# A change to a kernel

A Trainium2 kernel in raw Bass. Each change is traced through the code before it is run; then its result is given, and at the end why.

## The inputs

From the reference program:

~~~python
D_MODEL = 1024
BATCH = 1
SEQ = 256
DEPTH = 1
DEC_BATCH = 8
DEC_SEQ = 1
PAST_LEN = 2048
PAGE_SIZE = 128
N_META = 16
D_POOL = D_MODEL // 2
N_POOL_GROUPS = 4
POOL_GROUP = D_POOL // N_POOL_GROUPS
POOL_WINDOWS = (2, 4, 8, 16)
POOL_BUF = max(POOL_WINDOWS) - 1
D_CONV = D_MODEL // 2
CONV_WIDTH = 3
CONV_BUF = CONV_WIDTH - 1
D_IN_PROJ = D_POOL + 3 * D_CONV + 2 * D_MODEL
N_EXPERTS = 32
TOP_K = 4
D_FF = D_MODEL
SWIGLU_LIMIT = 7.0
SWIGLU_ALPHA = 1.702
MOE_BLOCK = 128
RMS_EPS = 1e-5
kernel_name = 'hybrid_pool_shortconv_moe_step'
_drawn_inputs = setup_inputs
def setup_inputs(seed: int = 0) -> dict:
    key = jax.random.key(seed)
    ks = jax.random.split(key, 24)
    n = jax.random.normal
    f32 = jnp.float32
    return {
        'x_prompt': n(ks[0], (BATCH, SEQ, D_MODEL), f32),
        'x_sample': n(ks[1], (DEC_BATCH, DEC_SEQ, D_MODEL), f32),
        'state_pool': n(ks[2], (DEPTH, DEC_BATCH, POOL_BUF, D_POOL), f32),
        'state_conv': n(ks[3], (DEPTH, DEC_BATCH, CONV_BUF, D_CONV), f32),
        'meta_tokens': n(ks[4], (N_META, D_MODEL), f32),
        'g_mix': 1.0 + 0.01 * n(ks[5], (DEPTH, D_MODEL), f32),
        'w_in': n(ks[6], (DEPTH, D_MODEL, D_IN_PROJ), f32) * D_MODEL ** -0.5,
        'w_pool_grp': n(ks[7], (DEPTH, N_POOL_GROUPS, POOL_GROUP, POOL_GROUP), f32) * POOL_GROUP ** -0.5,
        'pool_scale': 1.0 + 0.02 * n(ks[8], (DEPTH, D_POOL), f32),
        'w_pool_up': n(ks[9], (DEPTH, D_POOL, D_MODEL), f32) * D_POOL ** -0.5,
        'w_conv': n(ks[10], (DEPTH, CONV_WIDTH, D_CONV), f32) * CONV_WIDTH ** -0.5,
        'w_conv_out': n(ks[11], (DEPTH, D_CONV, D_MODEL), f32) * D_CONV ** -0.5,
        'w_o': n(ks[12], (DEPTH, D_MODEL, D_MODEL), f32) * D_MODEL ** -0.5,
        'g_ffn': 1.0 + 0.01 * n(ks[13], (DEPTH, D_MODEL), f32),
        'w_router': n(ks[14], (DEPTH, D_MODEL, N_EXPERTS), f32) * D_MODEL ** -0.5,
        'b_router': 0.01 * n(ks[15], (DEPTH, N_EXPERTS), f32),
        'w_gu': n(ks[16], (DEPTH, N_EXPERTS, D_MODEL, 2 * D_FF), f32) * D_MODEL ** -0.5,
        'b_gu': 0.01 * n(ks[17], (DEPTH, N_EXPERTS, 2 * D_FF), f32),
        'w_down': n(ks[18], (DEPTH, N_EXPERTS, D_FF, D_MODEL), f32) * D_FF ** -0.5,
        'b_down': 0.01 * n(ks[19], (DEPTH, N_EXPERTS, D_MODEL), f32),
        'g_final': 1.0 + 0.01 * n(ks[20], (D_MODEL,), f32),
    }
def setup_inputs(seed=0):
    import zlib
    import numpy as np
    out = dict(_drawn_inputs(seed))
    spreads = {}
    factors = {'b_gu': 8.0, 'b_down': 8.0, 'g_final': 5.868}
    for name, (base, spread) in spreads.items():
        noise = np.random.default_rng([zlib.crc32(name.encode()), seed]).standard_normal(out[name].shape)
        drawn = base * np.exp(spread * noise) if base else spread * noise
        out[name] = __import__('jax').numpy.asarray(drawn.astype(out[name].dtype))
    for name, factor in factors.items():
        out[name] = (out[name] * factor).astype(out[name].dtype)
    return out
~~~

## The kernel

This version passes the check below. Parts that the changes do not touch are left out, as marked.

~~~python
from contextlib import ExitStack
import concourse.bass as bass
from concourse import mybir
ALU = mybir.AluOpType
ACT = mybir.ActivationFunctionType
AXX = mybir.AxisListType.X
F32 = mybir.dt.float32
F32R = mybir.dt.float32r
BF16 = mybir.dt.bfloat16
I32 = mybir.dt.int32
U32 = mybir.dt.uint32
P = 128
D = 1024
KT = D // P
HALF = 512
CH = HALF // P
META, PROMPT, SAMPLE = 16, 256, 8
TOK = PROMPT + SAMPLE
COLS = META + TOK
NT = 3
WINDOWS = (2, 4, 8, 16)
PBUF, CBUF, CW = 15, 2, 3
E, TOPK = 32, 4
SLOTS = 64
ROUNDS = -(-TOK // SLOTS)
ITEMS = ROUNDS * E
LIMIT, ALPHA, EPS = 7.0, 1.702, 1e-5
PARTS_AT = (0, 32, 64)
ORDER = (2, 0, 1)
BD_AT = (32, 64, 96)
AHEAD = 4
HALVED = 5
WIN_SLOTS = 6
LAST_BANKS = (6, 0, 2)
# ... lines 35 to 41 stand in the diff
RANK_BANKS = (6, 4, 0)
COUNT_BANK = 7
TURN_BANKS = ((5, 6), (7, 0))
def build(nc, x_prompt, x_sample, state_pool, state_conv, meta_tokens, g_mix, w_in, w_pool_grp, pool_scale,
          w_pool_up, w_conv, w_conv_out, w_o, g_ffn, w_router, b_router, w_gu, b_gu, w_down, b_down, g_final,
          y_prompt, y_sample, new_pool_prompt, new_conv_prompt, new_pool_sample, new_conv_sample):
    with ExitStack() as ctx:
        def sb(name, shape, dt=F32):
            return ctx.enter_context(nc.sbuf_tensor(name, shape, dt))
        def sem(name):
            return ctx.enter_context(nc.semaphore(name))
        with nc.sbuf_tensor("win_low", [P, WIN_SLOTS, 2 * D], F32R) as win_low, \
                nc.sbuf_tensor("win_high", [P, 2, 2 * D], F32R) as win_high, \
                nc.sbuf_tensor("h_high", [P, KT, COLS], F32R) as h_high, \
                nc.sbuf_tensor("values", [P, 10880 - KT * COLS], F32), \
                nc.sbuf_tensor("cb_high", [P, CH, TOK], F32R) as cb_high, \
                nc.sbuf_tensor("pa_low", [P, CH, TOK], F32R) as pa_low, \
                nc.sbuf_tensor("cb_low", [P, CH, TOK], F32R) as cb_low, \
                nc.sbuf_tensor("between", [P, 14336 - 10880 - 3 * CH * TOK], F32), \
                nc.sbuf_tensor("pa_high", [P, CH, TOK], F32R) as pa_high, \
                nc.sbuf_tensor("end_of_ring", [P, 8 * 2 * D - 14336 - CH * TOK], F32), \
                nc.sbuf_tensor("h_low", [P, KT, COLS], F32R) as h_low, \
                nc.sbuf_tensor("rest_of_half", [P, CH * D - KT * COLS], F32), \
                nc.sbuf_tensor("pool_low", [P, CH, D], F32R) as pool_low:
            pass
        with nc.sbuf_tensor("first_slots", [P, 4, 2 * D], F32), \
                nc.sbuf_tensor("wo_high_1", [P, KT, HALF], F32R) as wo_high_1, \
                nc.sbuf_tensor("wo_low_1", [P, KT, HALF], F32R) as wo_low_1, \
                nc.sbuf_tensor("second_slots", [P, 7, 2 * D], F32), \
                nc.sbuf_tensor("m_low", [P, KT, PROMPT], F32R) as m_low, \
                nc.sbuf_tensor("wo_low_0", [P, KT, HALF], F32R) as wo_low_0, \
                nc.sbuf_tensor("wo_high_0", [P, KT, HALF], F32R) as wo_high_0:
            pass
        gu_ring = sb("gu_ring", [P, 2 * KT, 2 * D])
        down_ring = sb("down_ring", [P, KT, D])
        Y = sb("Y", [P, NT, D])
        with nc.sbuf_tensor("m_high", [P, 7, HALF], F32R) as m_high:
            pass
        XP = sb("XP", [P, 7, D], BF16)
        work = sb("work", [P, 2112])
        table = sb("table", [P, ITEMS + 2, 2 * NT])
        bias_gu = sb("bias_gu", [P, E, 2, CH, 2])
        ident = sb("ident", [P, P])
        slot_no = sb("slot_no", [P, 2 * SLOTS])
        pick = sb("pick", [P, NT, SLOTS], BF16)
        pick_first = sb("pick_first", [P, SLOTS])
        first_scale = sb("first_scale", [P, 1])
        pick_twice = sb("pick_twice", [P, NT, 2 * SLOTS])
        XgT = sb("XgT", [P, KT, SLOTS])
# ... lines 91 to 93 left out
        spread = sb("spread", [P, NT, P], F32R)
        spread_last = sb("spread_last", [P, NT, P], F32R)
        slot_gate = sb("slot_gate", [P, 1])
        slot_gate_last = sb("slot_gate_last", [P, 1])
        actT = sb("actT", [P, CH, 2, SLOTS])
# ... lines 99 to 104 stand in the diff
        cur = sb("cur", [P, NT])
        cur_back = sb("cur_back", [P, 2 * NT])
        stat = sb("stat", [P, 4, NT])
        more_sb = sb("more_sb", [P, 1], I32)
        PS = ctx.enter_context(nc.psum_tensor("PS", [P, 8, HALF], F32))
        hgu = work[:, 0:1024]
        sig = work[:, 1024:1536]
# ... lines 112 to 119 stand in the diff
        down_last = gu_ring[:, 0:4, :].rearrange("p s (k n) -> p (s k) n", k=2)
        g_fin_all = gu_ring[:, 4, 0:D]
        low = gu_ring[:, KT:2 * KT, :].rearrange("p k n -> p (k n)")
        uT = low[:, 2240:3360].rearrange("p (k t) -> p k t", t=COLS)
        cT = low[:, 3360:4480].rearrange("p (k t) -> p k t", t=COLS)
        bT = low[:, 4480:5536].rearrange("p (k t) -> p k t", t=TOK)
        cvT = low[:, 5536:6656].rearrange("p (k t) -> p k t", t=COLS)
        gatesT = low[:, 6656:10880].rearrange("p (k t) -> p k t", t=TOK)
        pmT = low[:, 10880:11936].rearrange("p (k t) -> p k t", t=TOK)
        paT = low[:, 11936:12992].rearrange("p (k t) -> p k t", t=TOK)
        cbT = low[:, 12992:14048].rearrange("p (k t) -> p k t", t=TOK)
        mT = low[:, 14336:16384].rearrange("p (k t) -> p k t", t=PROMPT)
        mT_samp = sb("mT_samp", [P, KT, SAMPLE])
        below = sb("below", [P, P])
        bgu_rows = low[:, 6656:6656 + HALF]
        pool_rows = low[0:SAMPLE * PBUF, 8704:9216]
        conv_rows = low[0:SAMPLE * CBUF, 9216:9728]
        param_rows = low[0:16, 9728:9856]
        g_mix_row = work[0:1, 0:D]
        one_row = work[0:1, D:D + P]
# ... lines 140 to 142 left out
        done_mark = sb("done_mark", [P, 1])
        eps = sb("eps", [P, 1])
        samp_second = sb("samp_second", [SAMPLE, D], BF16)
        XN1 = low[:, 10880:13952].rearrange("p (t n) -> p t n", t=NT)
        samp_stage = work[0:SAMPLE, 0:D]
        wr = sb("wr", [P, KT, E])
        br_all = sb("br_all", [P, E])
        bdown_rows = [Y[at:at + E, 2, :] for at in BD_AT]
        GT = [work[at:at + E, 1536:1536 + P] for at in BD_AT]
        rests = {(2, 0): rest_high[:], (2, 1): rest_low[:],
# ... lines 153 to 156 left out
        def route(where, n):
            at = taken[where]
# ... lines 159 to 161 left out
        ones = sb("ones", [P, P], BF16)
# ... lines 163 to 211 left out
        third_part = sem("third_part")
# ... lines 213 to 218 left out
        z_done = sem("z_done")
        z_kept = sem("z_kept")
        cv_done = sem("cv_done")
# ... lines 222 to 227 stand in the diff
        pa_ready = sem("pa_ready")
        branches = sem("branches")
        up_rounded = sem("up_rounded")
# ... lines 231 to 265 left out
        stored = sem("stored")
# ... lines 267 to 297 left out
        def h_pieces(h):
            return [h[:, 4 * q:4 * q + 4, META + P * t:META + P * t + P] for t in range(2) for q in range(2)] + \
                [h[:, :, COLS - SAMPLE:COLS], h[:, :, 0:META]]
        def turned_pieces():
# ... lines 302 to 307 stand in the diff
            elif n < 16:
                pe.wait_ge(cv_done, n - 11)
            else:
                pe.wait_ge(z_kept, n - 3)
        @block.sync
        def _(sp):
            sp.dma_start(g_mix_row, g_mix).then_inc(gmix_landed, 16)
            sp.dma_start(Y[:, 0, :], x_prompt[0, 0:P, :]).then_inc(x_landed[0], 16)
            def load_rows():
                for c in range(CH):
                    sp.dma_start(bgu_rows[E * c:E * c + E, :], b_gu[0, :, HALF * c:HALF * c + HALF]
# ... lines 319 to 335 left out
            def load_wo(h):
                sp.dma_start(wo_half[h], w_o[0].rearrange("(k p) n -> p k n", p=P)[:, :, HALF * h:HALF * h + HALF]
# ... lines 338 to 457 left out
            for t in range(2):
                sp.wait_ge(fin, t + 1)
                sp.dma_start(y_prompt[0, t * P:(t + 1) * P, :], Y[:, t, :]).then_inc(stored, 16)
            sp.wait_ge(fin, 3)
            sp.dma_start(y_sample[:, 0, :], Y[0:SAMPLE, 2, :]).then_inc(stored, 16)
            sp.wait_ge(stored, 16 * 9)
        @block.gpsimd
        def _(pool):
            nc.gpsimd.memset(ident[:], 0.0).then_inc(consts, 1)
# ... lines 467 to 487 left out
        def _(act):
            act.dma_start(Y[:, 1, :], x_prompt[0, P:2 * P, :]).then_inc(x_landed[1], 16)
            act.dma_start(Y[0:SAMPLE, 2, :], x_sample[:, 0, :]).then_inc(x_landed[2], 16)
            act.dma_start(Y[SAMPLE:SAMPLE + META, 2, :], meta_tokens).then_inc(x_landed[2], 16)
# ... lines 492 to 496 left out
            for t in range(NT):
                rows = slice(0, P if t < 2 else SAMPLE + META)
# ... lines 499 to 505 left out
            def round_half(half):
                act.wait_ge(win_landed[0], 16)
                nc.scalar.activation(by_chunk(win_high[:, 0, :], half), by_chunk(gu_ring[:, 0, :], half),
                                     ACT.Copy).then_inc(win_rounded, 1)
            def round_block(b):
# ... lines 511 to 513 left out
                nc.scalar.activation(win_high[:, b % 2, :], gu_ring[:, b % WIN_SLOTS, :],
                                     ACT.Copy).then_inc(win_rounded, 1)
            def round_up(half):
                act.wait_ge(up_landed, 16)
                nc.scalar.activation(pool_high[:, 2 * half:2 * half + 2, :], pool_up[:, 2 * half:2 * half + 2, :],
                                     ACT.Copy).then_inc(up_rounded, 1)
            def round_convout(half):
                act.wait_ge(convout_landed[half], 16)
# ... lines 522 to 530 stand in the diff
            for n, (high, turned) in enumerate(zip(h_pieces(h_high), turned_pieces())):
                act.wait_ge(x_turned, min(n + 1, 5))
                nc.scalar.activation(high, turned, ACT.Copy).then_inc(h_rounded, 1)
            round_half(1)
            round_block(1)
            act.dma_start(grp, w_pool_grp[0].rearrange("g c d -> c g d")).then_inc(grp_landed, 16)
            act.dma_start(new_pool_sample[0, :, 0:PBUF - 1, :], state_pool[0, :, 1:PBUF, :]).then_inc(stored, 16)
            act.dma_start(new_conv_sample[0, :, 0:CBUF - 1, :], state_conv[0, :, 1:CBUF, :]).then_inc(stored, 16)
            for b in range(NCHUNK // 2):
# ... lines 540 to 545 left out
                if b == 12:
                    round_up(0)
                    act.wait_ge(pa_ready, 4)
                    nc.scalar.activation(pa_high[:], paT, ACT.Copy).then_inc(pa_rounded, 1)
                if b == 13:
                    round_up(1)
                    nc.scalar.activation(cb_high[:], cbT, ACT.Copy).then_inc(cb_rounded, 1)
                if b == 15:
                    round_convout(1)
                if b == 4:
                    act.dma_start(wr[:].rearrange("p (m r) e -> p m r e", r=2),
                                  w_router[0].rearrange("(m p r) e -> p m r e", p=P, r=2)).then_inc(late_landed, 16)
# ... lines 558 to 576 stand in the diff
                nc.scalar.activation(wo_high[h][:, 4 * j:4 * j + 4, :], wo_half[h][:, 4 * j:4 * j + 4, :],
                                     ACT.Copy).then_inc(wo_rounded, 1)
            def round_m(k):
                act.wait_ge(summed, k + 1)
                nc.scalar.activation(m_high_of(k), mT[:, k, :].rearrange("p (t n) -> p t n", t=2),
                                     ACT.Copy).then_inc(m_rounded, 1)
# ... lines 583 to 586 left out
            round_m(1)
            round_wo(1, 0)
            round_m(2)
            round_m(3)
# ... lines 591 to 597 stand in the diff
                                     ACT.Copy).then_inc(samp_staged, 1)
            def root(n, t, squares):
                rows = slice(0, P if t < 2 else SAMPLE)
                sum_squares(t, rows, squares)
                act.wait_ge(meaned, n)
                nc.scalar.activation(stat[:, 2, t:t + 1], stat[:, 1, t:t + 1], ACT.Sqrt).then_inc(rooted, 1)
            def half_squares(n, t, h):
# ... lines 605 to 607 left out
                nc.scalar.activation(junk[rows, 0:HALF], Y[rows, t, HALF * h:HALF * h + HALF], ACT.Square,
# ... lines 609 to 614 left out
            def part(n, t, h):
                rows = slice(0, P if t < 2 else SAMPLE)
                cols = slice(HALF * h, HALF * h + HALF)
                dst = XP[:, t, cols] if t < 2 else XP[0:SAMPLE, 6, cols]
                nc.scalar.activation(dst, Y[rows, t, cols], ACT.Copy, scale=stat[rows, 3, t:t + 1]
                                     ).then_inc(first_part, 1)
            def next_part(n, t, h):
                rows = slice(0, P if t < 2 else SAMPLE)
                cols = slice(HALF * h, HALF * h + HALF)
                dst = XP[:, 2 + t, cols] if t < 2 else XP[PARTS_AT[1]:PARTS_AT[1] + SAMPLE, 6, cols]
                nc.scalar.activation(dst, rests[(t, h)][rows, :], ACT.Copy).then_inc(second_part, 1)
            def keep_turned(n, t, h):
                act.wait_ge(x2_turned, n + 1)
                if t < 2:
                    nc.scalar.activation(x2T[:, CH * h:CH * h + CH, P * t:P * t + P],
                                         PS[:, TURN_BANKS[t][h], :].rearrange("p (k t) -> p k t", k=CH),
                                         ACT.Copy).then_inc(x2_kept, 1)
                else:
                    nc.scalar.activation(x2T[:, :, 2 * P:TOK],
                                         PS[:, 4, 0:KT * SAMPLE].rearrange("p (k t) -> p k t", k=KT),
                                         ACT.Copy).then_inc(x2_kept, 1)
# ... lines 636 to 674 left out
            def back(i, way=spread, gate=slot_gate, bank=4):
                act.wait_ge(spread_turned, i + 1)
                nc.scalar.activation(way[:].rearrange("p t s -> p (t s)"), PS[:, bank, 0:NT * P],
                                     ACT.Copy).then_inc(spread_ready, 1)
                nc.scalar.activation(gate[:], PS[:, bank, NT * P:NT * P + 1], ACT.Copy).then_inc(spread_ready, 1)
            def high(i, gate=slot_gate, bank=4):
                act.wait_ge(down_used, 4 * i + 4)
                act.wait_ge(spread_ready, 2 * i + 2)
                nc.scalar.activation(y_high[:], PS[:, bank, :], ACT.Copy, scale=gate[:]).then_inc(high_ready, 1)
            def sigmoid(i):
                act.wait_ge(g_ready, i + 1)
                nc.scalar.activation(sig, hgu[:, 0:HALF], ACT.Sigmoid, scale=ALPHA).then_inc(sig_ready, 1)
            def keep_gate(i, first, before=0):
# ... lines 688 to 691 left out
                    act.wait_ge(act_ready, before + 1)
                nc.scalar.activation(hgu[:, 0:HALF], PS[:, 0, :], ACT.Copy).then_inc(gate_kept, 1)
                if not first:
                    back(before)
# ... lines 696 to 707 stand in the diff
            with act.Fori(0, more * E + (E - 3)) as m:
                item(m + 2, m + 1)
            last, before = more * E + (E - 1), more * E + (E - 2)
# ... lines 711 to 721 left out
        def _(pe):
            mm = nc.tensor.matmul
            pe.wait_ge(gmix_landed, 16)
            pe.wait_ge(dve, 1)
            for h in range(2):
                last = mm(PS[:, h, :], one_row, g_mix_row[:, HALF * h:HALF * h + HALF], start=True, stop=True)
            last.then_inc(gmix_spread, 1)
            pe.wait_ge(consts, 8)
            def warm(n):
                for _ in range(n):
                    mm(PS[:, 2, 0:P], ident[:], ident[:], start=True, stop=True)
            warm(WARM[0])
            for t in range(NT):
                pe.wait_ge(normed, 1 + t)
                rows = P if t < 2 else SAMPLE + META
                for k in range(KT):
                    out = PS[:, 4 + 2 * t + k // 4, P * (k % 4):P * (k % 4) + P] if t < 2 else \
                        PS[:, 3, rows * k:rows * k + rows]
                    last = nc.tensor.transpose(out, XN1[0:rows, t, P * k:P * k + P], ident[0:rows, 0:rows])
# ... lines 741 to 743 left out
            def turn_small_rows():
                pe.wait_ge(rows_landed, 144)
                nc.tensor.transpose(PS[:, 4, 8:24], param_rows, ident[0:16, 0:16])
                by_r = gffn_rows.rearrange("m (p r) -> m r p", r=2)
                for q in range(2):
                    last = nc.tensor.transpose(PS[:, 4, 24:32].rearrange("p (m r) -> p r m", r=2)[:, q, :], by_r[:, q, :],
                                               ident[0:CH, 0:CH])
                last.then_inc(rows_turned, 1)
                for j in range(CH):
                    last = nc.tensor.transpose(PS[:, 5, P * j:P * j + P],
                                               bgu_rows.rearrange("e (p j) -> e j p", j=CH)[:, j, :], ident[:])
                last.then_inc(rows_turned, 1)
                n = SAMPLE * PBUF
                for c in range(CH):
                    last = nc.tensor.transpose(PS[:, 6, n * c:n * c + n], pool_rows[:, P * c:P * c + P], ident[0:n, 0:n])
                last.then_inc(rows_turned, 1)
                n = SAMPLE * CBUF
                for c in range(CH):
# ... lines 762 to 768 stand in the diff
                if n >= 4:
                    z_evacuated(pe, n - 4)
                w_high, w_low = (part.rearrange("p (k n) -> p k n", k=KT)
                                 for part in (win_high[:, b % 2, :], win_low[:, b % WIN_SLOTS, :]))
                parts = ((w_high, h_high), (w_high, h_low), (w_low, h_high))
                def product(k, part, first, final):
                    w, h = parts[part]
                    return mm(PS[:, n % 4, 0:COLS - lo], w[:, k, P * (n % 2):P * (n % 2) + P], h[:, k, lo:COLS],
# ... lines 777 to 784 left out
                else:
                    pe.wait_ge(win_ready, b + 2)
                    for k in range(KT):
# ... lines 788 to 806 stand in the diff
                        mm(PS[:, 4 + g, 0:TOK], grp[:, g, :], pmT[:, g, :], start=True, stop=True
                           ).then_inc(grp_done, 1)
            def branch(n, m, of, weights, values):
                parts = tuple(zip(weights, values))
                for k in range(CH):
                    for part, (w, x) in enumerate(parts):
                        last = mm(PS[:, 4 + n % 4, 0:TOK], of(w, k, m), x[:, k, :],
# ... lines 814 to 833 left out
            def out_highs(t, h, ks=range(KT)):
                for k in ks:
                    pe.wait_ge(wo_rounded, 2 * h + k // 4 + 1)
                    pe.wait_ge(m_rounded, k + 1)
                    mm(PS[:, 2 * t + h, :], m_high_of(k)[:, t, :], wo_high[h][:, k, :], start=(k == 0), stop=False)
                    pe.wait_ge(m_split, k + 1)
                    last = mm(PS[:, 2 * t + h, :], m_low[:, k, P * t:P * t + P], wo_high[h][:, k, :],
                              start=False, stop=False)
                return last
            def out_lows(t, h, ks=range(KT)):
                for k in ks:
                    pe.wait_ge(wo_split, 2 * h + k // 4 + 1)
                    last = mm(PS[:, 2 * t + h, :], m_high_of(k)[:, t, :], wo_low[h][:, k, :], start=False,
# ... lines 847 to 853 left out
            def turn_samples():
                for k in range(KT):
                    last = nc.tensor.transpose(PS[:, 4, SAMPLE * k:SAMPLE * k + SAMPLE], by_row(SAMPLE, 2, k),
                                               ident[0:SAMPLE, 0:SAMPLE])
                last.then_inc(x2_turned, 1)
            def turn_rows(t, h):
                for k in range(CH):
                    last = nc.tensor.transpose(PS[:, TURN_BANKS[t][h], P * k:P * k + P], by_row(P, t, CH * h + k),
                                               ident[:])
                last.then_inc(x2_turned, 1)
            def route_rows(t, ks=range(KT)):
                rows = P if t < 2 else SAMPLE
                for k in ks:
                    last = mm(PS[0:rows, LOGIT_BANKS[t], E * t:E * t + E], x2T[:, k, P * t:P * t + rows], wr[:, k, :],
                              start=(k == 0), stop=(k == KT - 1))
                if ks[-1] == KT - 1:
# ... lines 870 to 878 stand in the diff
            for h in range(2):
                pe.wait_ge(wo_landed[h], 16)
            for k in range(KT):
                for q in range(4):
                    last = mm(PS[32 * q:32 * q + SAMPLE, 4, 0:256], mT_samp[:, k, :],
# ... lines 884 to 914 left out
            count(0, ones[:], 2, True, False)
            count(0, below_small[:], 0, False, True).then_inc(ranks, 1)
            count(1, ones[:], 2, True, False)
            count(1, ones[:], 0, False, False)
# ... lines 919 to 925 stand in the diff
                m, q = divmod(k, 2)
                for n, (part, t) in enumerate(parts):
                    last = mm(PS[:, 5, SLOTS * k:SLOTS * k + SLOTS],
                              XP[:, part, 2 * P * m:2 * P * m + 2 * P].rearrange("t (p r) -> t r p", r=2)[:, q, :],
                              pick[:, t, :], start=(first and n == 0), stop=(final and n == len(parts) - 1))
                return last
            pe.wait_ge(third_part, 4)
            pe.wait_ge(pick_early, 2)
            for k in range(KT):
                gather_parts(k, ((0, 0), (2, 0), (4, 0), (6, 2)), k == 0, False)
            pe.wait_ge(mask_ready, 3)
            count(1, below_small[:], 1, False, True).then_inc(ranks, 1)
# ... lines 938 to 950 stand in the diff
                    rows = P if t < 2 else SAMPLE
                    last = nc.tensor.transpose(PS[0:E, 4, P * t:P * t + rows], G[0:rows, t, :], ident[0:rows, 0:rows])
                last.then_inc(gt_turned, 1)
# ... lines 954 to 957 left out
            def scatter(t, way=spread, bank=6, bias=False):
                halves = [(h, slice(SLOTS * h, SLOTS * h + SLOTS)) for h in range(2)]
                if bias:
                    for h, _ in halves:
                        mm(PS[:, bank + h, :], GT[t], bdown_rows[t][:, HALF * h:HALF * h + HALF],
                           start=True, stop=False)
                for h, rows in halves:
                    mm(PS[:, bank + h, :], way[rows, t, :], y_high[rows, :], start=not bias, stop=False)
                for h, rows in halves:
                    last = mm(PS[:, bank + h, :], way[rows, t, :], y_low[rows, :], start=False, stop=True)
# ... lines 968 to 973 left out
            def gate_up(i, u, landed, two_before, bias=None):
                pe.wait_ge(xg_ready, i + 1)
                for k in range(KT):
# ... lines 977 to 980 left out
                    for b in range(2):
                        for h in range(2):
                            last = mm(PS[SLOTS * h:SLOTS * h + SLOTS, b, :], XgT[:, k, :],
# ... lines 984 to 1035 left out
            pe.wait_ge(third_part, 6)
# ... lines 1037 to 1065 left out
        def _(v):
            tt, ts, stt = nc.vector.tensor_tensor, nc.vector.tensor_scalar, nc.vector.scalar_tensor_tensor
# ... lines 1068 to 1093 left out
            def rstd(n, tiles):
                ts(stat[:, 1, tiles], stat[:, 0, tiles], 1.0 / D, EPS, ALU.mult, ALU.add).then_inc(meaned, 1)
# ... lines 1096 to 1098 left out
            for t in range(NT):
# ... lines 1100 to 1104 left out
                stt(XN1[rows, t, :], Y[rows, t, :], stat[rows, 3, t:t + 1], g_mix_all[rows, :], ALU.mult,
                    ALU.mult).then_inc(normed, 1)
# ... lines 1107 to 1112 left out
            def low_block(b):
                v.wait_ge(win_rounded, b + 1)
                tt(win_low[:, b % WIN_SLOTS, :], gu_ring[:, b % WIN_SLOTS, :],
                   win_high[:, b % 2, :].bitcast(F32), ALU.subtract).then_inc(win_ready, 1)
            for n, (turned, high, rest) in enumerate(zip(turned_pieces(), h_pieces(h_high), h_pieces(h_low))):
                v.wait_ge(h_rounded, n + 1 if n < 4 else 6)
                tt(rest, turned, high.bitcast(F32), ALU.subtract).then_inc(h_ready, 1)
# ... lines 1120 to 1122 left out
            def up_rest(half):
                v.wait_ge(up_rounded, half + 1)
                rows = slice(2 * half, 2 * half + 2)
                tt(pool_low[:, rows, :], pool_up[:, rows, :], pool_high[:, rows, :].bitcast(F32), ALU.subtract
                   ).then_inc(up_split, 1)
            def convout_rest(half):
                v.wait_ge(convout_rounded, half + 1)
                tt(conv_low[:, half, :], conv_out[:, half, :], conv_high[:, half, :].bitcast(F32), ALU.subtract
                   ).then_inc(convout_split, 1)
            end = META + PROMPT
            def pooling(g, w):
                src, span, bufs = uT[:, g, :], 1, [scr_a, scr_b]
                while span < w:
                    dst = bufs[0]
                    lo = 2 * span - 1
                    step(tt(dst[:, lo:end], src[:, lo:end], src[:, lo - span:end - span], ALU.add))
                    src, span, bufs = dst, 2 * span, bufs[::-1]
                step(stt(pmT[:, g, 0:PROMPT], src[:, META:end], 1.0 / w, uT[:, g, META:end], ALU.mult,
                         ALU.subtract))
                step(nc.vector.tensor_reduce(scr_a[:, 0:SAMPLE], poolT[:, g, :, PBUF + 1 - w:PBUF], AXX, ALU.add))
                step(tt(scr_a[:, 0:SAMPLE], scr_a[:, 0:SAMPLE], uT[:, g, end:COLS], ALU.add))
                stt(pmT[:, g, PROMPT:TOK], scr_a[:, 0:SAMPLE], 1.0 / w, uT[:, g, end:COLS], ALU.mult,
                    ALU.subtract).then_inc(pm_ready, 1)
# ... lines 1146 to 1152 stand in the diff
                acc, accs = scr_a[:, 0:PROMPT], scr_a[:, PROMPT:TOK]
                cv = cvT[:, c, :]
                mark(ts(acc, cv[:, META - 2:end - 2], tap[0], None, ALU.mult))
                step(ts(accs, convT[:, c, :, 0], tap[0], None, ALU.mult))
                mark(stt(acc, cv[:, META - 1:end - 1], tap[1], acc, ALU.mult, ALU.add))
                step(stt(accs, convT[:, c, :, 1], tap[1], accs, ALU.mult, ALU.add))
                mark(stt(acc, cv[:, META:end], tap[2], acc, ALU.mult, ALU.add))
                step(stt(accs, cv[:, end:COLS], tap[2], accs, ALU.mult, ALU.add))
                tt(cbT[:, c, :], scr_a[:, 0:TOK], bT[:, c, :], ALU.mult).then_inc(cb_ready, 1)
                v.wait_ge(cb_ready, c + 1)
            for b in range(NCHUNK // 2):
                if b + 2 < NCHUNK // 2:
                    low_block(b + 2)
                if b == 2:
                    keep_small_rows()
                    v.wait_ge(z_kept, 4)
                    v.wait_ge(rows_kept, 5)
                if 2 <= b < 6:
                    pooling(b - 2, WINDOWS[b - 2])
                if b in (6, 7):
# ... lines 1173 to 1178 stand in the diff
                    for g in range(CH):
                        v.wait_ge(grp_done, g + 1)
                        ts(paT[:, g, :], PS[:, 4 + g, 0:TOK], params[:, 8 + g:9 + g], None, ALU.mult
                           ).then_inc(pa_ready, 1)
                    up_rest(0)
                if b == 13:
                    v.wait_ge(pa_rounded, 1)
                    tt(pa_low[:], paT, pa_high[:].bitcast(F32), ALU.subtract).then_inc(pa_split, 1)
                    up_rest(1)
                    v.wait_ge(cb_rounded, 1)
                    tt(cb_low[:], cbT, cb_high[:].bitcast(F32), ALU.subtract).then_inc(cb_split, 1)
            v.wait_ge(z_kept, 28)
            for m in range(KT):
                v.wait_ge(pooled, m + 1)
                tt(gatesT[:, m, :], PS[:, 4 + m % 4, 0:TOK], gatesT[:, m, :], ALU.mult).then_inc(gated, 1)
                if m in (1, 3):
                    convout_rest(m // 2)
            for m in range(KT):
                v.wait_ge(branches, m + 1)
                v.wait_ge(gated, m + 1)
                step(tt(scr_a[:, 0:TOK], PS[:, 4 + m % 4, 0:TOK], gatesT[:, KT + m, :], ALU.mult))
                tt(mT[:, m, :], gatesT[:, m, 0:PROMPT], scr_a[:, 0:PROMPT], ALU.add).then_inc(summed, 1)
                tt(mT_samp[:, m, :], gatesT[:, m, PROMPT:TOK], scr_a[:, PROMPT:TOK], ALU.add).then_inc(mixed, 1)
                v.wait_ge(mixed, m + 1)
            mark(nc.vector.memset(ones[:], 1.0))
# ... lines 1204 to 1213 left out
            tt(wr[:], wr[:], g_ffn_cols.unsqueeze(2).to_broadcast([P, KT, E]), ALU.mult).then_inc(wr_ready, 1)
# ... lines 1215 to 1221 left out
            def residual(t, h):
                if t < 2:
                    v.wait_ge(wo_done, 2 * h + t + 2)
                    cols = slice(HALF * h, HALF * h + HALF)
                    tt(Y[:, t, cols], PS[:, 2 * t + h, :], Y[:, t, cols], ALU.add).then_inc(resid, 1)
                else:
                    v.wait_ge(samp_staged, 4)
                    tt(Y[0:SAMPLE, 2, :], samp_stage, Y[0:SAMPLE, 2, :], ALU.add).then_inc(resid, 1)
            def half_mean(n, t):
                rows = slice(0, P if t < 2 else SAMPLE)
                v.wait_ge(squared, NT + (1, 3, 4)[n])
                ts(stat[rows, 1, t:t + 1], stat[rows, 0, t:t + 1], 1.0 / D, EPS, ALU.mult, ALU.add).then_inc(meaned, 1)
# ... lines 1234 to 1238 left out
            def keep_rest(n, t, h):
                rows = slice(0, P if t < 2 else SAMPLE)
                cols = slice(HALF * h, HALF * h + HALF)
# ... lines 1242 to 1245 left out
            def keep_third(n, t, h):
                rows = slice(0, P if t < 2 else SAMPLE)
                cols = slice(HALF * h, HALF * h + HALF)
                v.wait_ge(second_part, n + 1)
                v.wait_ge(first_rest, n + 1)
                if t < 2:
                    tt(XP[:, 4 + t, cols], rests[(t, h)], XP[:, 2 + t, cols], ALU.subtract).then_inc(third_part, 1)
                else:
                    step(nc.vector.tensor_copy(samp_second[:, cols], XP[PARTS_AT[1]:PARTS_AT[1] + SAMPLE, 6, cols]))
                    tt(XP[PARTS_AT[2]:PARTS_AT[2] + SAMPLE, 6, cols], rests[(t, h)][rows, :], samp_second[:, cols],
                       ALU.subtract).then_inc(third_part, 1)
# ... lines 1257 to 1312 left out
            tt(first_scale[:], mask_small[:, 1, 0:1], stat[:, 3, 1:2], ALU.mult).then_inc(scale_ready, 1)
            v.wait_ge(scale_ready, 1)
            v.wait_ge(ranks, 3)
            stt(pick_first[:], slot_no[:, 0:SLOTS], PS[:, RANK_BANKS[1], E:E + 1],
                first_scale[:].to_broadcast([P, SLOTS]), ALU.is_equal, ALU.mult).then_inc(pick_ready, 1)
            def keep_gathered(count):
                v.wait_ge(gathered, count)
                tt(XgT[:], PS[:, 5, :].rearrange("p (k s) -> p k s", k=KT),
                   g_ffn_cols.unsqueeze(2).to_broadcast([P, KT, SLOTS]), ALU.mult).then_inc(xg_ready, 1)
            tt(ex, logits[:, :, 0:E], sought[:, :, 0:1].to_broadcast([P, NT, E]), ALU.subtract).then_inc(shifted, 1)
# ... lines 1323 to 1358 left out
            tt(G, ex, exs.unsqueeze(2).to_broadcast([P, NT, E]), ALU.mult).then_inc(mask_ready, 1)
# ... lines 1360 to 1387 left out
            def swiglu(i, e, acts=actT[:]):
# ... lines 1389 to 1398 left out
                stt(up, up, 1.0, gate, ALU.add, ALU.mult).then_inc(gu_product, 1)
                v.wait_ge(gu_product, i + 1)
                v.wait_ge(sig_ready, i + 1)
                tt(acts.rearrange("p j h s -> p (j h s)"), up, sig, ALU.mult).then_inc(act_ready, 1)
# ... lines 1403 to 1442 left out
            for t in range(NT):
# ... lines 1444 to 1446 left out
                stt(Y[rows, t, :], Y[rows, t, :], stat[rows, 3, t:t + 1], g_fin_all[rows, :], ALU.mult,
                    ALU.mult).then_inc(fin, 1)
# ... lines 1449 to 1470 left out
~~~

## The check

Each version is built for the chip and then run in the instruction-level simulator with its race detector on. The run must end, and the outputs must be finite and agree with the reference within bounds. A version can fail by a data race, a semaphore race, a deadlock, NaN or inf, wrong values, a read of memory that it has not written, or a refusal by the build. The simulator fills memory that was never written with NaN and refuses most reads of bytes that still belong to an earlier tile.

## Change 1, to the kernel above

~~~diff
--- before.py
+++ after.py
@@ -35,7 +35,9 @@
 NCHUNK = 32
 WARM = (8, 2, 2, 2)
 EW = E + 8 - TOPK
-FILL = (3, 2, 3)
+FILL = (2, 3)
+TAILS = PBUF + CBUF + 2 * SAMPLE
+NEAR = META - CBUF
 MARK = -1e38
 GONE = -3e38
 LOGIT_BANKS = (1, 2, 4)
@@ -99,6 +101,7 @@
         with nc.sbuf_tensor("rest_high", [P, HALF], F32) as rest_high, \
                 nc.sbuf_tensor("rest_low", [P, HALF], F32) as rest_low:
             pass
+        tail_rows = rest_high
         y_high = sb("y_high", [P, HALF], F32R)
         y_low = sb("y_low", [P, HALF], F32R)
         params = sb("params", [P, 32])
@@ -112,8 +115,8 @@
         act_last = work[:, HALF:2 * HALF].rearrange("p (j h s) -> p j h s", j=CH, h=2)
         poolT = work[:, 0:480].rearrange("p (c b r) -> p c b r", c=CH, r=PBUF)
         convT = work[:, 480:544].rearrange("p (c b r) -> p c b r", c=CH, r=CBUF)
-        tail_u = work[:, 544:1056]
-        tail_cv = work[:, 1056:1568]
+        tails = sb("tails", [P, CH, TAILS])
+        u_cols, cv_cols = tails[:, :, 0:PBUF + SAMPLE], tails[:, :, PBUF + SAMPLE:TAILS]
         scr_a = work[:, 1568:1840]
         scr_b = work[:, 1840:2112]
         x2T = work[:, 0:KT * TOK].rearrange("p (k t) -> p k t", t=TOK)
@@ -222,6 +225,7 @@
         dve = sem("dve")
         cb_ready = sem("cb_ready")
         pm_ready = sem("pm_ready")
+        tails_aside = sem("tails_aside")
         tails_turned = sem("tails_turned")
         tails_kept = sem("tails_kept")
         grp_done = sem("grp_done")
@@ -302,6 +306,8 @@
             last = PS[:, 3, 0:KT * (SAMPLE + META)].rearrange("p (k t) -> p k t", k=KT)
             return [PS[:, 4 + q, :].rearrange("p (k t) -> p k t", k=CH) for q in range(4)] + \
                 [last[:, :, 0:SAMPLE], last[:, :, SAMPLE:SAMPLE + META]]
+        def first_column(n):
+            return (0, NEAR, META, NEAR)[n // 4] if n < 16 else META
         def z_evacuated(pe, n):
             if n < 12:
                 pe.wait_ge(z_kept, n + 1)
@@ -522,9 +528,10 @@
                 nc.scalar.activation(conv_high[:, half, :], conv_out[:, half, :], ACT.Copy).then_inc(convout_rounded, 1)
             def keep_z(n):
                 if n < 12:
-                    dst, cols = ((uT, COLS), (cT, COLS), (bT, TOK))[n // 4]
+                    dst = (uT, cT[:, :, NEAR:COLS], bT)[n // 4]
                     act.wait_ge(z_done, n + 1)
-                    nc.scalar.activation(dst[:, n % 4, :], PS[:, n % 4, 0:cols], ACT.Copy).then_inc(z_kept, 1)
+                    nc.scalar.activation(dst[:, n % 4, :], PS[:, n % 4, 0:COLS - first_column(n)],
+                                         ACT.Copy).then_inc(z_kept, 1)
                 elif n >= 16:
                     act.wait_ge(z_done, n + 1)
                     nc.scalar.activation(gatesT[:, n - 16, :], PS[:, n % 4, 0:TOK], ACT.Sigmoid).then_inc(z_kept, 1)
@@ -558,19 +565,6 @@
                     act.dma_start(br_all[:], b_router.to_broadcast([P, E])).then_inc(late_landed, 16)
                     for rows in bdown_rows:
                         act.dma_start(rows, b_down[0]).then_inc(late_landed, 16)
-                if b == 10:
-                    act.wait_ge(tails_turned, 2)
-                    nc.scalar.activation(tail_u[0:PBUF + SAMPLE, :], PS[0:PBUF + SAMPLE, 5, :],
-                                         ACT.Copy).then_inc(tails_kept, 1)
-                    nc.scalar.activation(tail_cv[0:CBUF + SAMPLE, :], PS[0:CBUF + SAMPLE, 6, :],
-                                         ACT.Copy).then_inc(tails_kept, 1)
-                    act.wait_ge(tails_kept, 2)
-                    act.dma_start(new_pool_prompt[0, 0], tail_u[0:PBUF, :]).then_inc(stored, 16)
-                    act.dma_start(new_pool_sample[0, :, PBUF - 1, :], tail_u[PBUF:PBUF + SAMPLE, :]
-                                  ).then_inc(stored, 16)
-                    act.dma_start(new_conv_prompt[0, 0], tail_cv[0:CBUF, :]).then_inc(stored, 16)
-                    act.dma_start(new_conv_sample[0, :, CBUF - 1, :], tail_cv[CBUF:CBUF + SAMPLE, :]
-                                  ).then_inc(stored, 16)
             nc.scalar.preload_act_table(ACT.Sqrt)
             def round_wo(h, j):
                 act.wait_ge(wo_landed[h], 16)
@@ -591,7 +585,6 @@
             round_wo(1, 1)
             for k in range(4, KT):
                 round_m(k)
-            act.wait_ge(stored, 16 * 6)
             act.wait_ge(wo_done, 1)
             for q in range(4):
                 nc.scalar.activation(samp_stage[:, 256 * q:256 * q + 256], PS[32 * q:32 * q + SAMPLE, 4, 0:256],
@@ -696,12 +689,22 @@
             def item(i, before):
                 keep_gate(i, False, before)
                 high(before)
+            act.wait_ge(tails_turned, 1)
+            act.wait_ge(third_part, 6)
+            nc.scalar.activation(tail_rows[0:TAILS, :], PS[0:TAILS, 3, :], ACT.Copy).then_inc(tails_kept, 1)
+            act.wait_ge(tails_kept, 1)
+            at = PBUF + SAMPLE
+            act.dma_start(new_pool_prompt[0, 0], tail_rows[0:PBUF, :]).then_inc(stored, 16)
+            act.dma_start(new_pool_sample[0, :, PBUF - 1, :], tail_rows[PBUF:at, :]).then_inc(stored, 16)
+            act.dma_start(new_conv_prompt[0, 0], tail_rows[at:at + CBUF, :]).then_inc(stored, 16)
+            act.dma_start(new_conv_sample[0, :, CBUF - 1, :], tail_rows[at + CBUF:TAILS, :]).then_inc(stored, 16)
             keep_gate(0, True)
             act.wait_ge(gt_turned, 1)
             act.wait_ge(gt_kept, 1)
             for t in range(NT):
                 cols = P if t < 2 else SAMPLE
                 nc.scalar.activation(GT[t][:, 0:cols], PS[0:E, 4, P * t:P * t + cols], ACT.Copy).then_inc(gt_kept, 1)
+            act.wait_ge(stored, 16 * 6)
             item(1, 0)
             act.wait_ge(more_ready, 1)
             more = act.value_load(more_sb[0:1, 0:1], min_val=0, max_val=ROUNDS - 1)
@@ -762,7 +765,7 @@
                     last = nc.tensor.transpose(PS[:, 7, n * c:n * c + n], conv_rows[:, P * c:P * c + P], ident[0:n, 0:n])
                 last.then_inc(rows_turned, 1)
             for n in range(NCHUNK):
-                lo = 0 if n < 8 or 12 <= n < 16 else META
+                lo = first_column(n)
                 b = n // 2
                 if n == 4:
                     turn_small_rows()
@@ -788,19 +791,8 @@
                         for part in range(3):
                             last = product(k, part, k == 0 and part == 0, k == KT - 1 and part == 2)
                 last.then_inc(z_done, 1)
-                if n == 19:
-                    pe.wait_ge(cv_done, 4)
+                if n == 23:
                     pe.wait_ge(rows_kept, 5)
-                    for c in range(CH):
-                        last = nc.tensor.transpose(PS[0:PBUF + SAMPLE, 5, P * c:P * c + P],
-                                                   uT[:, c, COLS - SAMPLE - PBUF:COLS], ident[:])
-                    last.then_inc(tails_turned, 1)
-                    for c in range(CH):
-                        last = nc.tensor.transpose(PS[0:CBUF + SAMPLE, 6, P * c:P * c + P],
-                                                   cvT[:, c, COLS - SAMPLE - CBUF:COLS], ident[:])
-                    last.then_inc(tails_turned, 1)
-                if n == 23:
-                    pe.wait_ge(tails_kept, 2)
                     pe.wait_ge(pm_ready, 4)
                     pe.wait_ge(grp_landed, 16)
                     for g in range(CH):
@@ -870,9 +862,14 @@
                     last.then_inc(logits_done, 1)
             def count(at, lhsT, t, start, stop):
                 return mm(PS[:, RANK_BANKS[at] if at < NT else COUNT_BANK, E * at:E * at + E], lhsT, mask_small[:, t, :], start=start, stop=stop)
+            def turn_tails():
+                pe.wait_ge(tails_aside, 2)
+                for c in range(CH):
+                    last = nc.tensor.transpose(PS[0:TAILS, 3, P * c:P * c + P], tails[:, c, :], ident[:])
+                last.then_inc(tails_turned, 1)
             def fill(n):
                 for _ in range(n):
-                    mm(PS[:, 3, :], ones[:], XP[:, 0, 0:HALF], start=True, stop=True)
+                    mm(PS[:, 1, :], ones[:], XP[:, 0, 0:HALF], start=True, stop=True)
             pe.wait_ge(z_kept, 28)
             out_highs(0, 0)
             pe.wait_ge(mixed, 8)
@@ -919,7 +916,7 @@
             pe.wait_ge(pick_early, 1)
             pe.wait_ge(resid, 5)
             turn_rows(1, 1)
-            fill(FILL[0])
+            turn_tails()
             pe.wait_ge(x2_kept, 5)
             route_rows(1, range(4, 8))
             def gather_parts(k, parts, first, final):
@@ -938,13 +935,13 @@
             for n, t in enumerate(ORDER):
                 last = count(3, ones[:], t, n == 0, n == NT - 1)
             last.then_inc(counted, 1)
-            fill(FILL[1])
+            fill(FILL[0])
             pe.wait_ge(pick_ready, 1)
             for k in range(KT):
                 last = mm(PS[:, 5, SLOTS * k:SLOTS * k + SLOTS], by_row(P, 1, k), pick_first[:], start=False,
                           stop=(k == KT - 1))
             last.then_inc(gathered, 1)
-            fill(FILL[2])
+            fill(FILL[1])
             def turn_gates():
                 pe.wait_ge(mask_ready, 4)
                 for t in range(NT):
@@ -1146,7 +1143,7 @@
                 v.wait_ge(pm_ready, g + 1)
             def gated_value(c):
                 v.wait_ge(z_done, 13 + c)
-                tt(cvT[:, c, :], PS[:, c, 0:COLS], cT[:, c, :], ALU.mult).then_inc(cv_done, 1)
+                tt(cvT[:, c, NEAR:COLS], PS[:, c, 0:COLS - NEAR], cT[:, c, NEAR:COLS], ALU.mult).then_inc(cv_done, 1)
             def convolution(c):
                 v.wait_ge(cv_done, c + 1)
                 tap = [params[:, 12 + 4 * k + c:13 + 4 * k + c] for k in range(CW)]
@@ -1173,6 +1170,10 @@
                     v.wait_ge(z_kept, 12)
                     gated_value(2 * (b - 6))
                     gated_value(2 * (b - 6) + 1)
+                if b == 7:
+                    v.wait_ge(cv_done, 4)
+                    nc.vector.tensor_copy(u_cols, uT[:, :, COLS - SAMPLE - PBUF:COLS]).then_inc(tails_aside, 1)
+                    nc.vector.tensor_copy(cv_cols, cvT[:, :, COLS - SAMPLE - CBUF:COLS]).then_inc(tails_aside, 1)
                 if 8 <= b < 12:
                     convolution(b - 8)
                 if b == 12:
~~~

### Trace

**Step 1. The hunks, in order.**
1. `FILL` becomes (2, 3). `TAILS` = 15+2+16 = 33, `NEAR` = 14.
2. `tail_rows = rest_high`, the handle of a released scope.
3. `tail_u` and `tail_cv` go. New SBUF `tails` [128, 4, 33], with views `u_cols` (0:23) and `cv_cols` (23:33).
4. New semaphore `tails_aside`.
5. `first_column(n)`: 0, 14, 16, 14 by n//4, and 16 from n = 16.
6. `keep_z` writes `cT` from column 14 only.
7. The ScalarE block at `b == 10` goes, with its waits on `tails_turned` 2 and `tails_kept` 2 and four stores.
8. `act.wait_ge(stored, 16 * 6)` before `samp_stage` goes.
9. New ScalarE copy from PSUM bank 3 to `tail_rows[0:33]`, four stores, and a later `stored` 96 wait.
10. PE `lo = first_column(n)`.
11. The PE transposes at n = 19 go, with `cv_done` 4 and `tails_kept` 2. `rows_kept` 5 moves to n = 23.
12. New `turn_tails` into bank 3. `fill` moves from bank 3 to bank 1.
13. `turn_tails()` replaces the first `fill`.
14. `fill` indices are renumbered.
15. `gated_value` covers columns 14:280.
16. Two VectorE copies into `tails` at b = 7.

**Step 2. Are unwritten columns of `cT` or `cvT` read?**
COLS = 280. For n = 4..7 the PE writes `PS[:, n % 4, 0:266]` from `h[:, k, 14:280]`, and ScalarE copies 0:266 into `cT[:, c, 14:280]`. For n = 0 the width is 280, for n = 8 it is 264 = TOK, matching `bT`. For n = 12..15, `gated_value` reads `PS[:, c, 0:266]` and `cT[:, c, 14:280]`. The lowest read in `convolution` is `cv[:, META - 2:end - 2]`, column 14. The new copy reads 270:280. Every read lies inside the written range. The moving slice starts at element 14, which is element aligned, and has an even length of 266.

**Step 3. The copies into `tails`.**
`uT[:, :, 257:280]` is 23 wide and `cvT[:, :, 270:280]` is 10 wide, matching the views. `v.wait_ge(cv_done, 4)` covers the same-engine read of `cvT`: `gated_value` runs for c = 0, 1 at b = 6 and c = 2, 3 at b = 7. `v.wait_ge(z_kept, 12)` covers `uT`. The two writes are disjoint. `pe.wait_ge(tails_aside, 2)` needs both increments, so no partial count meets it. `tails` adds 528 bytes per partition; the total cannot be formed from the printed lines.

**Step 4. Do the removed waits leave an access uncovered?**
- `pe.wait_ge(cv_done, 4)`: `z_evacuated` for n = 16..19 waits on `cv_done` n−15, so 1..4. Still covered.
- `tails_kept` 2 guarded banks 5 and 6 against the ScalarE reads, which are gone. The remaining readers there are the small rows, and `pe.wait_ge(rows_kept, 5)` now precedes the `grp` matmuls into banks 4..7.
- `stored` 96 guarded `samp_stage = work[0:8, 0:1024]` against stores out of `work[:, 544:1568]`. No store reads `work` in the printed lines now. The two early stores go from DRAM to DRAM.

These close.

**Step 5. Is bank 3 free when `turn_tails` writes it?**
Bank 3 is 2t+h for t = 1, h = 1, read by `residual(1, 1)`. There are five residuals: four with t < 2 and one for the samples. `pe.wait_ge(resid, 5)` stands two lines above `turn_tails()`. The ScalarE read waits on `tails_turned` 1, attached to the last transpose. The Trainium skill, TensorE: Matmul & The Clock Gate, states that matmuls complete in program order, so one increment covers all four. The output [33, 128] matches the input [128, 33]. Later PE writes to bank 3, if any, are in lines left out.

**Step 6. Does `fill` collide in bank 1?**
Bank 1 is `LOGIT_BANKS[0]`, and `gate_up` writes banks 0 and 1. The first `fill` follows `pe.wait_ge(mask_ready, 3)`. The masks derive from the logits, and tile 0 is second in `ORDER`, so the VectorE read of the tile 0 logits lies upstream of that count. The reading lines themselves are left out. The later softmax reads `logits`, not PSUM, in `tt(ex, logits[...])`. `residual(0, 1)` is under `resid` 5. `gate_up` follows on the same engine in order. The printed lines show no collision.

**Step 7. Is `rest_high` free when ScalarE overwrites it?**
`rests[(2, 0)]` is `rest_high[:]`. Its printed readers are `next_part` on ScalarE and `keep_third` on VectorE. `keep_third(n)` waits on `second_part` n+1, then increments `third_part` on its last instruction; six pairs (t, h) give six increments. `act.wait_ge(third_part, 6)` therefore covers both readers. The copy writes all of rows 0:33 before the stores read them, with `act.wait_ge(tails_kept, 1)` between.

**Step 8. Can the new waits form a cycle?**
The six `next_part` calls lie above the new block on ScalarE. `tails_turned` needs only `resid` 5 and `tails_aside` 2. The PE itself waits on `third_part` 6 after its first gathers. `keep_gate(0, True)` comes after the new block, and no printed line makes `keep_third` depend on it. No cycle shows.

**Step 9. Who reuses the bytes of `rest_high`?**
The scope is released, and `y_high = sb(...)` is allocated next with the same size, so it takes those bytes, as the other released scopes do in this kernel. `high(0)` inside `item(1, 0)` writes `y_high[:]`. The stores read `tail_rows` asynchronously. The line between them is `act.wait_ge(stored, 16 * 6)`.

Which increments can reach 96? Two early state stores give 32 and the four new stores give 64. The three `y` stores wait on `fin`, which follows the whole expert loop and so follows this wait. Only those six DMAs can contribute, and 96 is their full total. The Trainium skill, DMA: Bandwidth & Descriptors, warns that partial counts on a shared semaphore prove nothing, but the full sum means all data has landed. The final `16 * 9` still equals 2+4+3 stores. `back(0)` before `high(0)` writes `spread` and `slot_gate`, allocated earlier. `y_low` overlays `rest_low`, which the stores do not read.

**Step 10. Row order of the stores.**
Rows 0:15 are `uT` columns 257:272, the last 15 prompt tokens. Rows 15:23 are columns 272:280, the samples. Rows 23:25 are `cvT` columns 270:272, and rows 25:33 are the samples. Shapes 15, 8, 2 and 8 match the four destinations. The ScalarE copy starts at partition 0 on both sides, and the odd start partitions occur only on DMA sources.

**Step 11. Weighing.**
No fault follows from the printed lines. The riskiest new access is the set of stores from `tail_rows`, whose bytes `high(0)` overwrites as `y_high`; `act.wait_ge(stored, 16 * 6)` before `item(1, 0)` closes it. Next is `fill` in bank 1, closed by `pe.wait_ge(mask_ready, 3)`. Remaining doubt rests on lines left out: later use of bank 3, the logits reads and SBUF space. The version is expected to pass.

Verdict before the run: it passes the check (chance of passing: 80 in 100).

### Result

The version passed the check. It also gave the right result on a Trainium2 chip.

## Why change 1 passed

A near version failed with a data race:

~~~text
PsumBankConflict: PSUM bank conflict (core 0): Activation READ(PS) and the earlier PE WRITE(PS) both use PSUM bank 3, partitions 0-31, and nothing orders them: the earlier instruction is PE instruction #1253 and engine Activation is only synchronized with PE instructions through #1250.
Prior Instruction I-2595 :  PE Matmult out=[dt.float32@PS_set+1536:[[4096, 128], [1, 512]]] in=[dt.bfloat16@XP_set:[[7168, 128], [1, 512]], dt.bfloat16@ones_set:[[128, 128], [1, 128]]] start_tensor_calc=True stop_tensor_calc=True tile_size=(128, 128) tile_position=(0, 0) 
[cut]
~~~

From that version to this one:

~~~diff
--- before.py
+++ after.py
@@ -36,5 +36,5 @@
 WARM = (8, 2, 2, 2)
 EW = E + 8 - TOPK
-FILL = (0, 2, 3)
+FILL = (2, 3)
 TAILS = PBUF + CBUF + 2 * SAMPLE
 NEAR = META - CBUF
@@ -870,5 +870,5 @@
             def fill(n):
                 for _ in range(n):
-                    mm(PS[:, 3, :], ones[:], XP[:, 0, 0:HALF], start=True, stop=True)
+                    mm(PS[:, 1, :], ones[:], XP[:, 0, 0:HALF], start=True, stop=True)
             pe.wait_ge(z_kept, 28)
             out_highs(0, 0)
@@ -918,5 +918,4 @@
             turn_rows(1, 1)
             turn_tails()
-            fill(FILL[0])
             pe.wait_ge(x2_kept, 5)
             route_rows(1, range(4, 8))
@@ -937,5 +936,5 @@
                 last = count(3, ones[:], t, n == 0, n == NT - 1)
             last.then_inc(counted, 1)
-            fill(FILL[1])
+            fill(FILL[0])
             pe.wait_ge(pick_ready, 1)
             for k in range(KT):
@@ -943,5 +942,5 @@
                           stop=(k == KT - 1))
             last.then_inc(gathered, 1)
-            fill(FILL[2])
+            fill(FILL[1])
             def turn_gates():
                 pe.wait_ge(mask_ready, 4)
~~~

The most fragile place is PSUM bank 3. `turn_tails` writes `PS[0:TAILS, 3, ...]`, and ScalarE copies it after `act.wait_ge(tails_turned, 1)`. That wait orders the copy behind the transposes only; it does nothing about later PE writes. `fill` runs after `turn_tails()`, so the line that keeps the read safe is `mm(PS[:, 1, :], ones[:], XP[:, 0, 0:HALF], ...)`: no printed PE call puts a write in bank 3 after the transposes. The calls of `scatter`, which writes `bank + h`, are left out.

The near version kept `fill` on `PS[:, 3, :]`. Its message names PE I-2595, a 512-column matmul of `XP` and `ones`, which is `fill`. It is PE instruction #1253, and Activation is synchronized only through #1250. The Activation read is likely the `tail_rows` copy; the message is cut there.

The rule is on the Trainium skill, PSUM — Partial Sum Buffer: two engines on one bank × quadrant at once raise `PSUM_COLLISION`, and colliding reads return wrong data. `fill` with `start=True` would also overwrite the transposed tails. No chip run of that version is shown (not run).

Before this change `fill` on bank 3 passed, since the tails were read from banks 5 and 6. In bank 1 the first `fill` follows `pe.wait_ge(mask_ready, 3)`. The `y_high` overwrite is held by `act.wait_ge(stored, 16 * 6)`, and 2+4 stores give 96.

The trace in hindsight. The forecast was right. Steps 5, 6 and 9 decided it. Step 5 missed the main point: it left later PE writes to bank 3 to left-out lines and never named the move of `fill` to bank 1 as the protection of the ScalarE read; Step 11 ranked other risks first. One sentence of Step 8 is false: `tails_turned` does not need only `resid` 5 and `tails_aside` 2, since `turn_tails()` also stands behind the printed `pe.wait_ge(pick_early, 1)` and every earlier PE wait. The pass shows that no cycle forms.

Step 6 rested on left-out logits reads, Step 7 on left-out calls for six `third_part` increments, Step 5 on left-out calls for five residuals. Step 9 inferred that `y_high` takes the bytes of `rest_high`. The pass settles space, bank 1 and later bank 3 use for the checker; the chip run gave the right result.

To carry over. When a change parks a result in a PSUM bank for a later ScalarE read, list every PE write to that bank between the producer and the read, filler matmuls included: the reader's wait on the producer does not hold back later PE writes.
